# A change to a kernel

A Trainium2 kernel in Tile. Each change is traced through the code before it is run; then its result is given, and at the end why.

## The inputs

From the reference program:

~~~python
D_MODEL = 1024
BATCH = 1
SEQ = 256
DEPTH = 1
SB_HEADS = 8
SB_HEAD_DIM = 64
SB_WIDTH = SB_HEADS * SB_HEAD_DIM
DIFF_HEADS = 4
DIFF_HEAD_DIM = 64
DIFF_V_DIM = 2 * DIFF_HEAD_DIM
DIFF_QK_WIDTH = DIFF_HEADS * 2 * DIFF_HEAD_DIM
DIFF_V_WIDTH = DIFF_HEADS * DIFF_V_DIM
N_BRANCHES = 2
IN_WIDTH = 3 * SB_WIDTH + 2 * DIFF_QK_WIDTH + DIFF_V_WIDTH + N_BRANCHES * D_MODEL
Q_BLOCK = 128
N_EXPERTS = 32
TOP_K = 4
D_EXPERT = D_MODEL
SWIGLU_LIMIT = 7.0
SWIGLU_ALPHA = 1.702
RMS_EPS = 1e-6
N_MOD = 6
kernel_name = 'hybrid_sb_diffattn_moe_block'
_drawn_inputs = setup_inputs
def setup_inputs(seed: int = 0) -> dict:
    key = jax.random.key(seed)
    ks = jax.random.split(key, 24)
    D = D_MODEL
    L = DEPTH
    def nrm(k, shape, std):
        return jax.random.normal(k, shape, jnp.float32) * std
    return {
        'x': nrm(ks[0], (BATCH, SEQ, D), 1.0),
        'c': nrm(ks[1], (BATCH, D), 1.0),
        'w_mod': nrm(ks[2], (L, D, N_MOD * D), 0.5 * D ** -0.5),
        'b_mod': nrm(ks[3], (L, N_MOD * D), 0.01),
        'g_pre_mix': 1.0 + nrm(ks[4], (L, D), 0.05),
        'g_post_mix': 1.0 + nrm(ks[5], (L, D), 0.05),
        'w_in': nrm(ks[6], (L, D, IN_WIDTH), D ** -0.5),
        'lambda_q1': nrm(ks[7], (L, DIFF_HEAD_DIM), 0.1),
        'lambda_k1': nrm(ks[8], (L, DIFF_HEAD_DIM), 0.1),
        'lambda_q2': nrm(ks[9], (L, DIFF_HEAD_DIM), 0.1),
        'lambda_k2': nrm(ks[10], (L, DIFF_HEAD_DIM), 0.1),
        'g_subln': 1.0 + nrm(ks[11], (L, DIFF_V_DIM), 0.05),
        'w_branch_sb': nrm(ks[12], (L, SB_WIDTH, D), SB_WIDTH ** -0.5),
        'w_branch_diff': nrm(ks[13], (L, DIFF_V_WIDTH, D), DIFF_V_WIDTH ** -0.5),
        'w_out': nrm(ks[14], (L, D, D), D ** -0.5),
        'g_pre_ffn': 1.0 + nrm(ks[15], (L, D), 0.05),
        'g_post_ffn': 1.0 + nrm(ks[16], (L, D), 0.05),
        'w_router': nrm(ks[17], (L, D, N_EXPERTS), D ** -0.5),
        'b_router': nrm(ks[18], (L, N_EXPERTS), 0.01),
        'w_gate_up': nrm(ks[19], (L, N_EXPERTS, D, 2 * D_EXPERT), D ** -0.5),
        'b_gate_up': nrm(ks[20], (L, N_EXPERTS, 2 * D_EXPERT), 0.01),
        'w_down': nrm(ks[21], (L, N_EXPERTS, D_EXPERT, D), D_EXPERT ** -0.5),
        'b_down': nrm(ks[22], (L, N_EXPERTS, D), 0.01),
    }
def setup_inputs(seed=0):
    import zlib
    import numpy as np
    out = dict(_drawn_inputs(seed))
    spreads = {}
    factors = {'lambda_k1': 200.0,
     'lambda_q2': 8.0,
     'lambda_k2': 8.0,
     'g_post_ffn': 4.062,
     'b_router': 2.814,
     'b_gate_up': 8.0,
     'b_down': 8.0,
     'lambda_q1': 64.0}
    for name, (base, spread) in spreads.items():
        noise = np.random.default_rng([zlib.crc32(name.encode()), seed]).standard_normal(out[name].shape)
        drawn = base * np.exp(spread * noise) if base else spread * noise
        out[name] = __import__('jax').numpy.asarray(drawn.astype(out[name].dtype))
    for name, factor in factors.items():
        out[name] = (out[name] * factor).astype(out[name].dtype)
    return out
~~~

## The kernel

This version passes the check below. Parts that the changes do not touch are left out, as marked.

~~~python
from contextlib import ExitStack
import concourse.bass as bass
import concourse.tile as tile
from concourse import mybir
from concourse._compat import with_exitstack
FT = mybir.dt.float32
FR = mybir.dt.float32r
I32 = mybir.dt.int32
U32 = mybir.dt.uint32
AF = mybir.ActivationFunctionType
OP = mybir.AluOpType
AX = mybir.AxisListType
PSUM = bass.MemoryType.PSUM
D = 1024
S = 256
NK = D // 128
E = 32
TOPK = 4
EPS = 1e-6
LAM_INIT = 0.2
N_SPLIT = 2
EXP_LN = "natural_log_exp_and_others"
ENGINES = [mybir.EngineType.PE, mybir.EngineType.Activation, mybir.EngineType.DVE, mybir.EngineType.Pool]
FREE = (0, E - 1)
CHUNKS = ((64, 32), (96, 32), (128, 64), (192, 64))
class Slots:
    def __init__(self, nc):
        self.nc = nc
        self.items = []
        self.queue = {}
        self.gone = set()
        self.pools = {}
        self.tiles = {}
        self.parts = {}
        self.halves = {}
        self.behind = {}
        self.issued = 0
    def occupant(self, name, slot):
        self.queue.setdefault(slot, []).append(name)
    def add(self, src, shape, slot, pieces=1):
        self.items.append((src, shape, slot, pieces))
        self.occupant(len(self.items) - 1, slot)
        return len(self.items) - 1
    def ready(self, name, slot):
        q = self.queue[slot]
        at = q.index(name)
        return slot in self.pools and all(o in self.gone for o in q[:at])
    def pump(self):
        while self.issued < len(self.items):
            src, shape, slot, pieces = self.items[self.issued]
            if not self.ready(self.issued, slot):
                return
            t = self.pools[slot].tile([128] + list(shape), FT, name=f"w{slot}", tag=f"w{slot}")
            if not isinstance(src, list):
                src = [src[:, i * shape[0] // pieces:(i + 1) * shape[0] // pieces] for i in range(pieces)]
            n = shape[0] // len(src)
            parts = [(t[:, i * n:(i + 1) * n], part) for i, part in enumerate(src)]
            self.tiles[self.issued] = t
            self.parts[self.issued] = parts
            now = parts[:len(parts) // 2] if self.issued in self.halves else parts
            for i, at in self.halves.items():
                if at == self.issued:
                    now = now + self.parts[i][len(self.parts[i]) // 2:]
            for dst, part in now:
                self.nc.sync.dma_start(dst, part)
            for dst, part in self.behind.get(self.issued, ()):
                self.nc.sync.dma_start(dst, part)
            self.issued += 1
    def data(self, name, slot, shape, dt=FT):
        assert self.ready(name, slot), name
        return self.pools[slot].tile(shape, dt, name=name, tag=f"w{slot}")
    def again(self, i, slot):
        src, shape, _, _ = self.items[i]
        self.tiles[i] = self.pools[slot].tile([128] + list(shape), FT, name=f"w{slot}", tag=f"w{slot}")
        self.nc.gpsimd.dma_start(self.tiles[i], src)
    def done(self, *names):
        self.gone.update(names)
        self.pump()
    def get(self, i):
        return self.tiles[i]
@with_exitstack
def hybrid_layer(ctx: ExitStack, tc: tile.TileContext, x, c, w_mod, b_mod, g_pre_mix, g_post_mix,
# ... lines 83 to 87 left out
    W = Slots(nc)
    def rows_of(src, q, n):
        return src[q * n * 128:(q + 1) * n * 128].rearrange("(k p) f -> p k f", p=128)
    def pairs_of(src, q, n):
        return src[q * n * 128:(q + 1) * n * 128].rearrange("(p k) f -> p k f", k=n)
    def mod_item(g, q, slot, pieces=1):
        c0, width = MODS[g]
        n = 4096 // width
        i_mod.setdefault(g, []).append(W.add(rows_of(w_mod[0, :, c0:c0 + width], q, n), (n, width), slot, pieces))
    def win_item(g, slot, pieces=1):
        i_win.append(W.add(w_in[0, :, g * 512:(g + 1) * 512].rearrange("(k p) f -> p k f", p=128), (8, 512), slot,
                           pieces))
    MODS = {"g": (2048, 1024), "h": (3072, 1024), "s": (4096, 1024), "f": (5120, 1024)}
# ... lines 101 to 113 left out
    W.halves = {i: i_mod["a", 1][0] for i in i_win}
# ... lines 115 to 119 left out
    for name, slot in (("sb", 4), ("df", 5), ("gt", 6), ("yT", 7)):
# ... lines 121 to 126 left out
    def moe_slot():
        return order[(len(W.items) - i_moe) % len(order)]
# ... lines 129 to 135 left out
    early = ctx.enter_context(tc.tile_pool(name="early", bufs=1))
    for slot in range(8):
        W.pools[slot] = early
    keep = ctx.enter_context(tc.tile_pool(name="keep", bufs=1))
    small = ctx.enter_context(tc.tile_pool(name="small", bufs=2))
# ... lines 141 to 144 left out
    xt = tokens.enter_context(tc.tile_pool(name="tokens", bufs=1, side="right")).tile([128, 2, D], FT, name="xt")
# ... lines 146 to 162 left out
    def feature(k, base=0):
        at = base + k // 2 * 256 + k % 2
        return slice(at, at + 255, 2)
    ident = keep.tile([128, 128], FT, name="ident")
# ... lines 167 to 169 left out
    ones = keep.tile([128, 128], FT, name="ones")
    nc.vector.memset(ones, 1.0)
    eps = keep.tile([128, 1], FT, name="eps")
    nc.vector.memset(eps, EPS)
    iota = keep.tile([128, S], FT, name="iota")
    nc.gpsimd.iota(iota, pattern=[[1, S]], base=1, channel_multiplier=0, allow_small_or_imprecise_dtypes=True)
    cols = keep.tile([128, 89], FT, name="cols")
    modc = keep.tile([128, 48], FT, name="modc")
    af = keep.tile([128, NK], FT, name="af")
    bcol = keep.tile([128, E * 16], FT, name="bcol")
    br = keep.tile([128, E], FT, name="br")
    ggf = keep.tile([128, NK], FT, name="ggf")
    comb = keep.tile([128, 2, E], FT, name="comb")
    rank = keep.tile([128, 2, E], FT, name="rank")
    arm = keep.tile([1, E + 1], I32, name="arm")
    cnt = keep.tile([1, E], I32, name="cnt")
    rs = keep.tile([128, 2], FT, name="rs")
    m8 = keep.tile([128, 2, 8], FT, name="m8")
    oh = keep.tile([128, 2, TOPK, E], FT, name="oh")
    msk = keep.tile([128, 2, E], FT, name="msk")
    def col(name, n=NK):
        return cols[:, cuts[name]:cuts[name] + n]
    state_act = {}
    def rstd_of(ssum, n, name, w=1, more=None, out=None):
        r = small.tile([128, w], FT, name=name + "_r") if out is None else out
        bias = eps
        if more is not None:
            bias = small.tile([128, 1], FT, name="rb")
            nc.scalar.activation(bias, more, AF.Identity, bias=eps, scale=1.0 / n)
        nc.scalar.activation(r, ssum, AF.Ln, bias=bias, scale=1.0 / n)
        state_act["exp"] = nc.scalar.activation(r, r, AF.Exp, scale=-0.5)
        return r
    class Mod:
        def __init__(self, g, psp, sbp, mtag, ptag, stag):
            self.g, self.psp, self.sbp, self.ptag, self.stag = g, psp, sbp, ptag, stag
            self.c0, self.width = MODS[g]
            self.w = self.width // 4
            self.ps = psp.tile([128, self.w], FT, name="ps_mod", tag=mtag)
        def step(self, q):
            n = 4096 // self.width
            wt = W.get(i_mod[self.g][q])
            for kk in range(n):
                k = q * n + kk
                for s in range(4):
                    state_act["step"] = mm(self.ps[32 * s:32 * s + 32, :], cact[:, k, :],
                                           wt[:, kk, self.w * s:self.w * (s + 1)],
                                           start=(k == 0), stop=(k == NK - 1), skip_group_check=True)
            W.done(i_mod[self.g][q])
        def spread(self, k):
            wt = W.get(i_mod[self.g][k // 4])[:, k % 4, :]
            if k == 0:
                self.acc = self.sbp.tile([128, self.width], FT, name="mod_acc", tag="macc", bufs=1)
                nc.vector.tensor_scalar(self.acc, wt, sg[:, k:k + 1], None, op0=OP.mult)
            else:
                nc.vector.scalar_tensor_tensor(self.acc, wt, sg[:, k:k + 1], self.acc, op0=OP.mult, op1=OP.add)
            if k % 4 == 3:
                W.done(i_mod[self.g][k // 4])
        def gather_spread(self):
            for s in range(4):
                mm(self.ps[32 * s:32 * s + 32, :], ones[:, :32], self.acc[:, self.w * s:self.w * (s + 1)],
                   start=True, stop=True, skip_group_check=True)
            self.finish()
        def finish(self):
            rw = self.sbp.tile([128, self.w], FT, name="mod_rows", tag=self.stag)
            nc.vector.tensor_copy(rw, self.ps)
            nj = self.w // 128
            pt = self.psp.tile([128, nj, 128], FT, name="ps_modt", tag=self.ptag)
            for j in range(nj):
                at = feature(j) if self.g in ("h", "s") else slice(j * 128, (j + 1) * 128)
                state_act["mod"] = nc.tensor.transpose(pt[:, j, :], rw[:, at], ident)
            m0 = self.c0 // 128
            b0 = cuts["b_mod"] + m0
# ... lines 242 to 245 left out
    def mod(m):
        return modc[:, 8 * m:8 * m + 8]
    def bcast_row(dst, colt, psp, ptag, copy=nc.vector.tensor_copy):
        for h in range(2):
            pb = psp.tile([128, 4, 128], FT, name="ps_bc", tag=ptag)
            for j in range(4):
                k = 4 * h + j
                nc.tensor.transpose(pb[:, j, :], colt[:, k:k + 1].to_broadcast([128, 128]), ident)
            copy(dst[h], pb.rearrange("p a b -> p (a b)"))
    hx = ctx.enter_context(tc.tile_pool(name="hx", bufs=1))
    left = ExitStack()
    mq = left.enter_context(tc.tile_pool(name="mixl", bufs=1))
    dram = ctx.enter_context(tc.tile_pool(name="dram", bufs=1, space=bass.MemoryType.DRAM))
    x1_far = dram.tile([128, 2, D], FT, name="x1_far")
    def late_slot(slot):
        W.pools[slot] = ctx.enter_context(tc.tile_pool(name=f"late{slot}", bufs=1))
        W.pump()
    def close_left():
        left.close()
        late_slot(8)
    with tc.tile_pool(name="mix", bufs=1, side="right") as mp, \
            tc.tile_pool(name="work", bufs=3, side="right") as wk, \
            tc.tile_pool(name="psp", bufs=3, space=PSUM) as psp, tc.tile_pool(name="psa", bufs=4, space=PSUM) as psa, \
            tc.tile_pool(name="psm", bufs=1, space=PSUM) as psm:
        def proj_ps(shape, name):
            return psp.tile(shape, FT, name=name, tag="p")
        def att_ps(shape, name):
            return psa.tile(shape, FT, name=name, tag="a")
        def wk3(shape, name, dt=FT):
            return wk.tile(shape, dt, name=name, tag="tc", bufs=3)
        cact = mp.tile([128, NK, 32], FT, name="cact")
        wra = mp.tile([128, NK, E], FT, name="wra")
        cst = mp.tile([128, E], FT, name="cst")
        sumi = mp.tile([128, E], FT, name="sumi")
        nc.vector.tensor_reduce(sumi, ident.rearrange("p (s e) -> p e s", e=E), AX.X, OP.add)
        wr = mp.tile([128, NK, E], FT, name="wr")
        nuinc = mp.tile([128, 128], FT, name="nuinc")
# ... lines 283 to 285 left out
        ustr = mp.tile([128, 128], FT, name="ustr")
        nc.gpsimd.tensor_tensor(ustr, ones, nuinc, op=OP.add)
        nones = mp.tile([128, 128], FT, name="nones")
        nc.vector.memset(nones, -1.0)
        dist = mp.tile([128, 384], FT, name="dist")
# ... lines 291 to 297 left out
        lv = mp.tile([128, 4, 64], FT, name="lv")
        pc = proj_ps([128, NK], "ps_c")
        nc.tensor.transpose(pc, crow, ident[:8, :8])
        nc.vector.tensor_copy(cols[:, 0:8], pc)
        sg = mp.tile([128, NK], FT, name="sg")
        nc.scalar.activation(sg, col("c"), AF.Exp, scale=-1.0)
        nc.vector.tensor_scalar(sg, sg, 1.0, None, op0=OP.add)
        nc.vector.reciprocal(sg, sg)
        nc.vector.tensor_tensor(sg, sg, col("c"), op=OP.mult)
        nc.vector.tensor_copy(cact, sg[:, :, None].to_broadcast([128, NK, 32]))
        def make_cols():
            pc = proj_ps([128, 128], "ps_c")
            nc.tensor.transpose(pc[:, :81], rows, ident[:81, :81])
            nc.vector.tensor_copy(cols[:, 8:89], pc[:, :81])
            pc2 = proj_ps([128, 2, 12], "ps_c2")
            for j in range(2):
                nc.tensor.transpose(pc2[:, j, :], rows2[:, j:j + 255:2], ident[:12, :12])
            for i, n, at in ((0, 8, cuts["b_mod"] + 24), (8, 4, cuts["g_pre_ffn"])):
                nc.vector.tensor_copy(cols[:, at:at + 2 * n].rearrange("p (s j) -> p j s", j=2), pc2[:, :, i:i + n])
        y1 = first[:, 0:2, :]
        pys = []
        def make_y():
            for t in range(2):
                ss = small.tile([128, 1], FT, name="ss")
                nc.scalar.activation(y1[:, t, :], xt[:, t, :], AF.Square, accum_out=ss)
                r = rstd_of(ss, D, "rx")
                nc.vector.tensor_scalar(y1[:, t, :], xt[:, t, :], r, None, op0=OP.mult)
            for k2 in range(4):
                pys.append(att_ps([128, 2, S], "ps_y"))
# ... lines 327 to 332 left out
        am = mp.tile([128, NK], FT, name="am")
        hT = hx.tile([128, 2, NK, S], FR, name="hT", tag="hT")
        def mod_half(g, half, then=None):
            m = Mod((g, half), psm, wk, "m", "m", "tc")
            m.step(0)
            if then:
                with tc.issue_after(state_act["step"].ins):
                    then()
            m.finish()
        def make_h(half):
            ks = slice(4 * half, 4 * half + 4)
            nc.vector.scalar_tensor_tensor(am[:, ks], mod(1)[:, ks], 1.0, col("g_pre_mix")[:, ks], op0=OP.add,
                                           op1=OP.mult)
            for k in range(4 * half, 4 * half + 4):
                hx = wk3([128, S], "hx")
                nc.scalar.activation(hx, pys[k // 2][:, k % 2, :], AF.Identity, bias=mod(0)[:, k:k + 1],
                                     scale=am[:, k:k + 1])
                nc.vector.tensor_copy(hT[:, 0, k, :], hx)
                state_act["h"] = nc.vector.tensor_tensor(hT[:, 1, k, :], hx, hT[:, 0, k, :].bitcast(FT),
                                                         op=OP.subtract)
        def split(w):
            hi = mq.tile(list(w.shape), FR, name="whi", tag="wh", bufs=N_SPLIT)
            lo = mq.tile(list(w.shape), FR, name="wlo", tag="wl", bufs=N_SPLIT)
            nc.scalar.copy(hi, w)
            nc.vector.tensor_tensor(lo, w, hi.bitcast(FT), op=OP.subtract)
            return hi, lo
        def passes(w_pair, x_pair):
            return ((w_pair[0], x_pair[0]), (w_pair[0], x_pair[1]), (w_pair[1], x_pair[0]))
# ... lines 361 to 384 left out
        def next_quarter():
            split_ahead(N_SPLIT)
            return ready.pop(0)
# ... lines 388 to 402 left out
        def unit_V(g, q, dst):
# ... lines 404 to 406 left out
            for t in range(2):
# ... lines 408 to 413 left out
                if q == 3:
                    nc.scalar.copy(dst[:, t, :], ps)
        def to(dst, scale=None):
            def evac(f0, ps):
                if f0:
                    nc.vector.tensor_scalar(dst[:, f0:f0 + 2, :], ps, scale or 1.0, None, op0=OP.mult)
                else:
                    nc.scalar.activation(dst[:, f0:f0 + 2, :], ps, AF.Copy, scale=scale or 1.0)
            return evac
# ... lines 423 to 444 left out
        def diagonal(t):
            dg = t.rearrange("p (a b) -> p a b", b=128)[:, 0:3:2, :]
            nc.gpsimd.affine_select(out=dg, in_=dg, pattern=[[0, 2], [1, 128]], compare_op=OP.is_gt, fill=0.0,
                                    base=0, channel_multiplier=-1)
        def sb_z(hp):
# ... lines 450 to 457 left out
            for s in range(2):
                ab = wk.tile([128, 384], FT, name="ab", tag="ta", bufs=4)
# ... lines 460 to 462 left out
                rm = wk.tile([128, 384], FT, name="rm", tag="tb", bufs=2)
# ... lines 464 to 467 left out
        def sb_c(hp):
            pzs, rms = sbt[hp]
            aTs = []
            for pz, rm in zip(pzs, rms):
                mm(pz, nuinc, rm, start=False, stop=False, skip_group_check=True)
                mm(pz[:, 128:256], nones, rm[:, 256:384], start=False, stop=True, skip_group_check=True)
                aT = wk3([128, 384], "aT")
                nc.scalar.activation(aT, pz, AF.Exp)
                diagonal(aT)
                aTs.append(aT)
            sbt[hp] = aTs
# ... lines 479 to 492 left out
        lp = mp.tile([128, 2, 64], FT, name="lp")
        ls = mp.tile([128, 2], FT, name="ls")
        lam = mp.tile([128, 1], FT, name="lam")
        gsub = mp.tile([128, 1], FT, name="gsub")
        def find_lambda():
            with tc.issue_after(state_act["h"].ins):
                nc.vector.tensor_tensor(lp, lv[:, 0:4:2, :], lv[:, 1:4:2, :], op=OP.mult)
            nc.vector.tensor_reduce(ls, lp, AX.X, OP.add)
            nc.scalar.activation(ls, ls, AF.Exp)
            nc.vector.tensor_tensor(lam, ls[:, 0:1], ls[:, 1:2], op=OP.subtract)
            nc.vector.tensor_scalar(lam, lam, LAM_INIT, None, op0=OP.add)
            nc.vector.tensor_scalar(gsub, col("g_subln", 1), 1.0 - LAM_INIT, None, op0=OP.mult)
        dft = {}
        cut = (slice(0, 128), slice(128, 384))
        def df_z(h):
            qd, kd, _ = data["df"]
            slope = 2.0 ** (-2.0 * (h + 1))
            mx = small.tile([128, 2, 2], FT, name="mx")
            sm = small.tile([128, 2, 2], FT, name="sm")
# ... lines 512 to 517 left out
            for s in range(2):
                z = wk.tile([128, 384], FT, name="z", tag="ta", bufs=4)
# ... lines 520 to 533 left out
        def df_o(h):
# ... lines 535 to 539 left out
            wT = wk.tile([128, 384], FT, name="wT", tag="tb", bufs=2)
# ... lines 541 to 547 left out
            sd = small.tile([128, 2], FT, name="sd")
# ... lines 549 to 556 left out
        def df_t(h):
            od = dft[h]
            yd = data["yd"]
            pt = att_ps([128, S], "ps_ot")
            for qb in range(2):
                nc.tensor.transpose(pt[:, qb * 128:(qb + 1) * 128], od[:, qb, :], ident)
            nc.scalar.activation(yd[0][:, h, :], pt, AF.Copy, scale=gsub)
            nc.vector.scalar_tensor_tensor(yd[1][:, h, :], pt, gsub, yd[0][:, h, :].bitcast(FT), op0=OP.mult,
                                           op1=OP.subtract)
        mods = {}
        def mod_step(g, k):
            if k == 0:
                mods[g] = Mod(g, psm, wk, "m", "m", "tc")
            mods[g].spread(k)
        def mod_part(g, q):
            if q == 0:
                mods[g] = Mod(g, psm, wk, "m", "m", "tc")
            mods[g].step(q)
            if q == 1:
                mods[g].finish()
        def mod_end(g):
            mods[g].gather_spread()
        def preload_exp_ln():
            nc.scalar.preload_act_table_set(EXP_LN)
        def late_loads():
            with tc.issue_after(state_act["h"].ins):
                nc.gpsimd.dma_start(br, bass.AP(tensor=b_router.tensor, offset=b_router.offset, ap=[[0, 128], [1, E]]))
                nc.gpsimd.dma_start(wr.rearrange("p (q k) e -> p q (k e)", k=2),
                                    w_router[0].rearrange("(q p k) e -> p q (k e)", p=128, k=2))
                for i, src in enumerate((lambda_q1, lambda_k1, lambda_q2, lambda_k2)):
                    nc.gpsimd.dma_start(lv[:, i, :], bass.AP(tensor=src.tensor, offset=src.offset,
                                                             ap=[[0, 128], [1, 64]]))
        after = {}
# ... lines 590 to 595 left out
        before = {0: ((mod_half, "c", 0, make_cols), (make_y,), (mod_half, "a", 0), (make_h, 0)), 2: ((mod_half, "c", 1),),
                  3: ((mod_half, "a", 1),), 4: ((make_h, 1), (late_loads,))}
# ... lines 598 to 612 left out
        gtm = [wk.tile([128, 512], FT, name="gtm", tag="ta", bufs=4) for _ in range(2)]
        ggm = mp.tile([128, NK], FT, name="ggm")
# ... lines 615 to 629 left out
        mg = hx.tile([128, 2, NK, S], FR, name="mg", tag="hT")
# ... lines 631 to 646 left out
        W.done("gt", "yT")
        nc.vector.tensor_tensor(ggf, mod(5), col("g_post_ffn"), op=OP.mult)
        pso, pqs, xTs, tms, sss = {}, {}, {}, {}, {}
        pr = psm.tile([128, 2, E], FT, name="ps_r", tag="m")
        def out_unit(k2, h):
            if k2 == 0:
                for t in range(2):
                    pso[t, h] = att_ps([128, 512], "ps_out")
            wp = next_quarter()
            for t in range(2):
                for kk in range(2):
                    k = 2 * k2 + kk
                    for i, (w, a) in enumerate(passes(wp, (0, 1))):
                        mm(pso[t, h], mg[:, a, k, t * 128:(t + 1) * 128], w[:, kk, :],
                           start=(k == 0 and i == 0), stop=(k == NK - 1 and i == 2), skip_group_check=True)
        ss1 = small.tile([128, 2, 2], FT, name="ss1")
        ss2 = small.tile([128, 2, 2], FT, name="ss2")
        def out_half(t, h):
            if h == 0 and t:
                both = wk.tile([128, 2, 512], FT, name="tm2", tag="macc", bufs=1)
                tms[t, 0], tms[t, 1] = both[:, 0, :], both[:, 1, :]
            elif not t:
                tms[t, h] = wk.tile([128, 512], FT, name="tm", tag="ta", bufs=4)
            sq = wk3([128, 512], "sq")
            nc.scalar.activation(sq, pso[t, h], AF.Square, accum_out=ss1[:, h, t:t + 1])
            nc.vector.tensor_tensor(tms[t, h], pso[t, h], gtm[h], op=OP.mult)
        ro = [None, None]
        def new_x(t, h):
            hs = slice(h * 512, (h + 1) * 512)
            nc.vector.scalar_tensor_tensor(xt[:, t, hs], tms[t, h], ro[t], xt[:, t, hs], op0=OP.mult,
                                           op1=OP.add)
            nc.scalar.activation(pso[t, h], xt[:, t, hs], AF.Square, accum_out=ss2[:, h, t:t + 1])
        def route_T(t, h):
            px = proj_ps([128, 4, 128], "ps_x1")
            for j in range(4):
                k = 4 * h + j
                nc.tensor.transpose(px[:, j, :], xt[:, t, feature(k)], ident)
            xTs[t, h] = wk3([128, 4, 128], "xT")
            if h:
                nc.scalar.copy(xTs[t, h], px)
            else:
                nc.vector.tensor_copy(xTs[t, h], px)
        def route_mm(t, h):
            if h == 0:
                pqs[t] = att_ps([128, 128], "ps_q")
            for s in range(4):
                mm(pqs[t][32 * s:32 * s + 32, :], wra[:, 4 * h + s, :], xTs[t, h][:, s, :], start=(h == 0),
                   stop=(h == 1), skip_group_check=True)
        top = {}
        def route_top(t):
            if t == 0:
                top["lg"] = wk3([128, 2, E], "lg")
                top["ix"] = small.tile([128, 2, 8], U32, name="ix")
            lgs, ix = top["lg"], top["ix"]
            lq = wk3([128, 128], "lq")
            nc.vector.tensor_copy(lq, pqs[t])
            pl = att_ps([128, E], "ps_l")
            mm(pl, lq, sumi, start=True, stop=True)
            nc.vector.scalar_tensor_tensor(lgs[:, t], pl, rs[:, t:t + 1], cst, op0=OP.mult, op1=OP.add)
            nc.vector.max(m8[:, t, :], lgs[:, t])
            nc.vector.max_index(ix[:, t], m8[:, t, :], lgs[:, t])
        def route_rank():
            ixf = small.tile([128, 2, TOPK], FT, name="ixf")
            nc.vector.tensor_scalar(ixf, top["ix"][:, :, :TOPK], 1.0, None, op0=OP.add)
            nc.vector.tensor_tensor(oh.rearrange("p t j e -> p (t j) e"),
                                    iota[:, None, :E].to_broadcast([128, 2 * TOPK, E]),
                                    ixf.rearrange("p t j -> p (t j)")[:, :, None].to_broadcast([128, 2 * TOPK, E]),
                                    op=OP.is_equal)
            state_act["msk"] = nc.vector.tensor_reduce(msk, oh.rearrange("p t j e -> p t e j"), AX.X, OP.add)
            mm(pr.rearrange("p t e -> p (t e)"), ustr, msk.rearrange("p t e -> p (t e)"), start=True, stop=False,
               skip_group_check=True)
            mm(pr[:, 1, :], ones, msk[:, 0, :], start=False, stop=True, skip_group_check=True)
            nc.vector.scalar_tensor_tensor(rank, pr, 1.0, msk, op0=OP.add, op1=OP.mult)
        def normed(t, h, part):
            hs = slice(h * 512, (h + 1) * 512)
            x = xt[:, t, hs].rearrange("p (m j) -> p j m", j=2)
            hi, lo = (xn[:, t, a, hs].rearrange("p (j m) -> p j m", j=2) for a in range(2))
            if part == 0:
                nc.scalar.activation(hi, x, AF.Copy, scale=rs[:, t:t + 1])
            else:
                nc.vector.scalar_tensor_tensor(lo, x, rs[:, t:t + 1], hi.bitcast(FT), op0=OP.mult, op1=OP.subtract)
        for k2 in range(4):
            for h in range(2):
# ... lines 730 to 733 left out
                        if h:
                            ro[t] = rstd_of(ss1[:, 1, t:t + 1], D, "ro", more=ss1[:, 0, t:t + 1])
        close_left()
        for t in range(2):
            for h in range(2):
                new_x(t, h)
            nc.scalar.dma_start(x1_far[:, t, :], xt[:, t, :])
            rstd_of(ss2[:, 1, t:t + 1], D, "rs", more=ss2[:, 0, t:t + 1], out=rs[:, t:t + 1])
        for t in range(2):
            for h in range(2):
                route_T(t, h)
        xn = hx.tile([128, 2, 2, D], FR, name="xn", tag="hT")
        for t in range(2):
# ... lines 747 to 755 left out
        route_rank()
        with tc.issue_after(state_act["msk"].ins):
            for t in range(2):
                normed(t, 1, 1)
# ... lines 760 to 762 left out
    pairs = ctx.enter_context(tc.tile_pool(name="pairs", bufs=1, side="right"))
    mk = ctx.enter_context(tc.tile_pool(name="moe", bufs=1, side="right"))
    wk = ctx.enter_context(tc.tile_pool(name="ework", bufs=1, side="right"))
    aov = mk.tile([128, 256], FT, name="aov")
    rp = mk
    bd = wk.tile([2 * E, 512], FT, name="bd", tag="st_e")
    for h in range(2):
        nc.gpsimd.dma_start(bd[h * E:(h + 1) * E, :], b_down[0, :, h * 512:(h + 1) * 512])
    psy = ctx.enter_context(tc.tile_pool(name="psy", bufs=1, space=PSUM))
    pst = ctx.enter_context(tc.tile_pool(name="pst", bufs=2, space=PSUM))
    yps = [[psy.tile([128, 512], FT, name=f"y{t}{h}") for h in range(2)] for t in range(2)]
    def counts():
        pn = pst.tile([1, E], FT, name="ps_n", tag="t")
        for t in range(2):
            mm(pn, ones[:, 0:1], msk[:, t, :], start=(t == 0), stop=(t == 1))
        cf = wk.tile([1, 3, E + 2], FT, name="cf", tag="so")
        nc.vector.memset(cf, 0.0)
        nc.vector.tensor_copy(cnt, pn)
        nc.vector.tensor_scalar(cf[:, 0, 2:E], pn[:, 1:E - 1], 64.0, None, op0=OP.is_gt)
        nc.vector.scalar_tensor_tensor(cf[:, 1, 0:E], cf[:, 0, 0:E], 2.0, cf[:, 0, 1:E + 1], op0=OP.mult, op1=OP.add)
        nc.vector.tensor_scalar(cf[:, 2, 0:E], pn, 96.0, 4.0, op0=OP.is_gt, op1=OP.mult)
        for e in FREE:
            nc.vector.tensor_scalar(cf[:, 2, e:e + 1], pn[:, e:e + 1], 64.0, 4.0, op0=OP.is_gt, op1=OP.mult)
        nc.vector.tensor_reduce(cf[:, 1, E:E + 1], cf[:, 2, 0:E], AX.X, OP.max)
        nc.vector.tensor_tensor(cf[:, 1, E - 1:E], cf[:, 1, E - 1:E], cf[:, 1, E:E + 1], op=OP.add)
        nc.vector.tensor_copy(arm, cf[:, 1, 0:E + 1])
    def weights():
        pw = rp.tile([128, 2, TOPK], FT, name="pw")
        ng = rp.tile([128, 2], FT, name="ng")
        nc.vector.tensor_scalar(ng, m8[:, :, 0], -1.0, None, op0=OP.mult)
        sm4 = rp.tile([128, 2], FT, name="sm4")
        for t in range(2):
            nc.scalar.activation(pw[:, t, :], m8[:, t, :TOPK], AF.Exp, bias=ng[:, t:t + 1], accum_out=sm4[:, t:t + 1])
        nc.vector.reciprocal(sm4, sm4)
        nc.vector.tensor_tensor(pw, pw, sm4[:, :, None].to_broadcast([128, 2, TOPK]), op=OP.mult)
        for t in range(2):
            nc.vector.tensor_tensor(oh[:, t], oh[:, t], pw[:, t, :, None].to_broadcast([128, TOPK, E]), op=OP.mult)
            nc.vector.tensor_reduce(comb[:, t, :], oh[:, t].rearrange("p j e -> p e j"), AX.X, OP.add)
    psg = ctx.enter_context(tc.tile_pool(name="psg", bufs=1, space=PSUM))
    def modulated(dst, src, k):
        if k % 2:
            nc.scalar.activation(dst, src, AF.Identity, bias=bf[:, k:k + 1], scale=af[:, k:k + 1])
        else:
            nc.vector.tensor_scalar(dst, src, af[:, k:k + 1], bf[:, k:k + 1], op0=OP.mult, op1=OP.add)
    def sorted_feature(k):
        at = k // 4 * 512 + k % 2 * 256 + k % 4 // 2 * 128
        return slice(at, at + 128)
    def gather(experts, s0, C, tag, between=None):
        n = len(experts)
        e0 = experts[0]
        p = wk.tile([128, 2, n, C], FR, name="p", tag="p" if n > 1 else "pwt")
# ... lines 814 to 816 left out
        xe = wk.tile([128, NK, n, C], FT, name="xe", tag=tag)
        w = 2 if n * C > 128 or between else 4
        for k0 in range(0, NK, w):
            px = pst.tile([128, w, n * C], FT, name="ps_x", tag="t")
            for j in range(w):
                for t in range(2):
                    for a in range(2):
                        mm(px[:, j, :], xn[:, t, a, sorted_feature(k0 + j)], p[:, t].rearrange("p a b -> p (a b)"),
                           start=(t == 0 and a == 0), stop=(t == 1 and a == 1))
            for j in range(w):
                k = k0 + j
                modulated(xe[:, k].rearrange("p a b -> p (a b)"), px[:, j, :], k)
            if between and k0:
                between(xe, range(k0 - w, k0))
        return xe
    def scatter_rows(e, s0, tag, C):
        n = 128 // C
        pw = wk.tile([128, 2, n, C], FT, name="pwt", tag="pwt")
        for t in range(2):
            nc.vector.tensor_scalar(pw[:, t], iota[:, None, s0:s0 + C].to_broadcast([128, n, C]),
                                    rank[:, t, e:e + 1], comb[:, t, e:e + 1], op0=OP.is_equal, op1=OP.mult)
        pp = pst.tile([128, S], FT, name="ps_s", tag="t")
        for t in range(2):
            nc.tensor.transpose(pp[:, t * 128:(t + 1) * 128], pw[:, t].rearrange("p a b -> p (a b)"), ident)
        st = wk.tile([128, S], FT, name="st_e", tag=tag)
        nc.scalar.copy(st, pp)
        return st
    def gu_banks(n=2):
        return [psg.tile([128, 512], FT, name="ps_g", tag=f"g{b}") for b in range(n)]
    def up_mm(e, C, xe, release=False, pg=None, ks=range(NK)):
        n = 128 // C
        nb = 4 // n
        if pg is None:
            pg = gu_banks(nb)
        for k in ks:
            wt = W.get(i_gu[e][k // 2])
            for b in range(nb):
                for s in range(n):
                    c0 = s * nb * 512 + b * 512
                    last = mm(pg[b][s * C:(s + 1) * C, :], xe[:, k, :], wt[:, k % 2, c0:c0 + 512],
                              start=(k == 0), stop=(k == NK - 1), skip_group_check=True)
                    if k == ks[0]:
                        state_act["up"] = last
                    state_act["up_end"] = last
            if release and k % 2:
                W.done(i_gu[e][k // 2])
        return pg
    def up_out(pg, b, tag, bufs):
        gu = wk.tile([128, 512], FT, name="gu", tag=tag, bufs=bufs)
        if b % 2:
            nc.vector.tensor_copy(gu, pg[b])
        else:
            nc.scalar.copy(gu, pg[b])
        return gu
    def up_act(e, C, b, gu, act):
        pt = pst.tile([128, 4, 128], FT, name="ps_t", tag="t")
        for j in range(4):
            nc.tensor.transpose(pt[:, j, :], gu[:, j:j + 509:4], ident)
        gate = wk.tile([128, 4, 64], FT, name="gate", tag="gate")
        up = wk.tile([128, 4, 64], FT, name="up", tag="up")
        sig = act[:, 4 * b:4 * b + 4, :]
        for m, dst in enumerate((gate, up)):
            b0 = e * 16 + 8 * m
            if C == 64:
                nc.vector.tensor_tensor(dst, pt[:, :, 64 * m:64 * m + 64],
                                        bcol[:, b0 + 4 * b:b0 + 4 * b + 4, None].to_broadcast([128, 4, 64]),
                                        op=OP.add)
            else:
                bias = bcol[:, b0:b0 + 8].rearrange("p (s j) -> p j s", j=4)
                nc.vector.tensor_tensor(dst.rearrange("p j (s c) -> p j s c", c=C),
                                        pt[:, :, 64 * m:64 * m + 64].rearrange("p j (s c) -> p j s c", c=C),
                                        bias[:, :, :, None].to_broadcast([128, 4, 2, C]), op=OP.add)
        nc.vector.tensor_scalar(gate, gate, 7.0, None, op0=OP.min)
        state_act["sig"] = nc.scalar.activation(sig, gate, AF.Sigmoid, scale=1.702)
        nc.vector.tensor_scalar(up, up, 7.0, -7.0, op0=OP.min, op1=OP.max)
        nc.vector.scalar_tensor_tensor(up, up, 1.0, gate, op0=OP.add, op1=OP.mult)
        nc.vector.tensor_tensor(sig, sig, up, op=OP.mult)
    def down_32(e, act, tag):
        pd = pst.tile([128, 512], FT, name="ps_d", tag="t")
        for k in range(NK):
            wt = W.get(i_dn[e][k // 4])
            a = act[:, k % 4, (k // 4) * 32:(k // 4) * 32 + 32]
            for h in range(2):
                c0 = 64 * h + 32 * (k % 2)
                mm(pd[c0:c0 + 32, :], a, wt[:, k % 4, h * 512:(h + 1) * 512], start=(k < 2), stop=(k >= NK - 2),
                   skip_group_check=True)
        dn = wk.tile([128, 512], FT, name="dn", tag=tag)
        nc.vector.tensor_copy(dn, pd)
        return dn
    def down_mm(e, C, act, first=0, release=False, then=None):
# ... lines 907 to 909 left out
        else:
            pds = [pst.tile([128, 512], FT, name="ps_d", tag="t")] * 2
# ... lines 912 to 923 left out
    def down_64(e, act):
        dn = wk.tile([128, 512], FT, name="dn", tag="guo")
        nc.vector.tensor_copy(dn, down_mm(e, 64, act)[0])
        return dn
    def down(e, release=True, then=None):
        pds = down_mm(e, 64, acts[e], e % 2, release, then)
        if e % 2 == 0:
            dns[e // 2] = pairs.tile([128, 2, 2, 512], FR, name="dn2", tag="dn")
        for h in range(2):
            rows = slice(64 * (h ^ (e % 2)), 64 * (h ^ (e % 2)) + 64)
            hi, lo = (dns[e // 2][rows, h, a, :] for a in range(2))
            weight = wsl[e // 2][rows, h:h + 1]
            state_act["down"] = nc.scalar.activation(hi, pds[h][rows, :], AF.Copy, scale=weight)
            nc.vector.scalar_tensor_tensor(lo, pds[h][rows, :], weight, hi.bitcast(FT), op0=OP.mult, op1=OP.subtract)
    def scatter_pair(e):
        pw = wk.tile([128, 2, 3, 64], FT, name="pw2", tag="pwt")
        for t in range(2):
            for i in range(3):
                nc.vector.tensor_scalar(pw[:, t, i], iota[:, 0:64], rank[:, t, e + i % 2:e + i % 2 + 1],
                                        comb[:, t, e + i % 2:e + i % 2 + 1], op0=OP.is_equal, op1=OP.mult)
        pp = pst.tile([128, 2, S], FT, name="ps_s", tag="t")
        for h in range(2):
            for t in range(2):
                nc.tensor.transpose(pp[:, h, t * 128:(t + 1) * 128],
                                    pw[:, t, h:h + 2].rearrange("p a b -> p (a b)"), ident)
        sts[e // 2] = wk.tile([128, 2, S], FR, name="st2", tag="st_e")
        wsl[e // 2] = wk.tile([128, 2], FT, name="wsl", tag="wsl", bufs=2)
        nc.vector.tensor_reduce(wsl[e // 2], pp, AX.X, OP.add)
        nc.vector.tensor_scalar(sts[e // 2], pp, 0.0, None, op0=OP.is_gt)
    def add_pair(p):
        for t in range(2):
            for h in range(2):
                for a in range(2):
                    mm(yps[t][h], sts[p][:, h, t * 128:(t + 1) * 128], dns[p][:, h, a, :],
                       start=False, stop=False, skip_group_check=True)
    def more_scatter(e, i, a):
        s0, C = CHUNKS[i]
        st = scatter_rows(e, s0, "so", C)
        scatter(down_64(e, a) if C == 64 else down_32(e, a, "guo"), st)
    def scatter(dn, st):
        for t in range(2):
            for h in range(2):
                mm(yps[t][h], st[64 * h:64 * h + 64, t * 128:(t + 1) * 128], dn[64 * h:64 * h + 64, :],
                   start=False, stop=False, skip_group_check=True)
    def scatter_bias():
        c2 = wk.tile([128, 2, 2, E], FT, name="c2", tag="pwt")
        nc.vector.tensor_copy(c2, comb[:, :, None, :].to_broadcast([128, 2, 2, E]))
        pct = pst.tile([2 * E, S], FT, name="ps_ct", tag="t")
        for t in range(2):
            nc.tensor.transpose(pct[:, t * 128:(t + 1) * 128], c2[:, t].rearrange("p a e -> p (a e)"), ident)
        ct = wk.tile([2 * E, S], FT, name="ct", tag="so")
        nc.vector.tensor_copy(ct, pct)
        for t in range(2):
            for h in range(2):
                mm(yps[t][h], ct[h * E:(h + 1) * E, t * 128:(t + 1) * 128], bd[h * E:(h + 1) * E, :], start=True,
                   stop=False, skip_group_check=True)
    ov = aov.rearrange("p (j m) -> p j m", m=64)
    def more_down(e):
        s0, C = CHUNKS[0]
        scatter(down_32(e, ov, "guo"), scatter_rows(e, s0, "so", C))
    def more_up(e):
        s0, C = CHUNKS[0]
        for bank in gu_banks():
            nc.tensor.transpose(bank[:, :128], ident, ident)
        xo = gather([e], s0, C, "xo")[:, :, 0, :]
        pg = up_mm(e, C, xo, pg=[pst.tile([128, 512], FT, name="ps_go", tag="t")])
        up_act(e, C, 0, up_out(pg, 0, "guo", 1), ov)
    def load(t, j):
        return nc.values_load(t[0:1, j:j + 1], engines=ENGINES, min_val=0, max_val=S)
    def rest(e, i):
        s0, C = CHUNKS[i]
        with tc.If(load(cnt, e) > s0):
            xo = gather([e], s0, C, "xo")[:, :, 0, :]
            pg = [pst.tile([128, 512], FT, name="ps_go", tag="t") for _ in range(C // 32)]
            for half in range(2):
                for q in range(2):
                    W.again(i_gu[e][2 * half + q], free_slots[q])
                up_mm(e, C, xo, False, pg, range(4 * half, 4 * half + 4))
            for q in range(2):
                W.again(i_dn[e][q], free_slots[q])
            a = wk.tile([128, C // 8, 64], FT, name="ao", tag="xo")
            for b in range(C // 32):
                up_act(e, C, b, up_out(pg, b, "guo", 1), a)
            st = scatter_rows(e, s0, "so", C)
            scatter(down_64(e, a) if C == 64 else down_32(e, a, "guo"), st)
            if i + 1 < len(CHUNKS):
                rest(e, i + 1)
    def hint(j):
        tc.mark_branch_hint_location(f"more{j}", "LikelyTaken", ENGINES[:1])
    def more(j):
        with tc.If(load(arm, j) > 0, label=f"more{j}"):
            if j > 1:
                with tc.If(load(cnt, j - 1) > 64):
                    more_down(j - 1)
            if j < E - 1:
                with tc.If(load(cnt, j) > 64):
                    more_up(j)
            else:
                for bank in gu_banks():
                    nc.tensor.transpose(bank[:, :128], ident, ident)
                with tc.If(load(arm, E) > 0):
                    streamed = dict(W.tiles)
                    for e in range(E):
                        rest(e, int(e not in FREE))
                    W.tiles = streamed
    last_slots = [W.items[k][2] for k in i_gu[E - 1]]
    free_slots = [W.items[k][2] for k in i_dn[E - 3]]
    quads, gus, acts, sts, wsl, dns = {}, {}, {}, {}, {}, {}
    def gather_quad(j, between=None):
        quads[j // 4] = gather([j, j + 1, j + 2, j + 3], 0, 64, "xe", between)
    def activate(j, b):
        if b == 0:
            acts[j] = wk.tile([128, 8, 64], FT, name="act", tag="act", bufs=2)
        up_act(j, 64, b, gus[j][b], acts[j])
    pgs = []
    def first_up(xe, ks):
        if ks[0] == 0:
            pgs[:] = gu_banks()
        up_mm(0, 64, xe[:, :, 0, :], True, pgs, ks)
    for j in range(E):
        if j == 0:
            gather_quad(0, first_up)
        else:
            if j == 1:
                scatter_bias()
            more(j)
        xe = quads[j // 4][:, :, j % 4, :]
        pg = up_mm(j, 64, xe, True) if j else up_mm(0, 64, xe, True, pgs, range(NK - 2, NK))
        gus[j] = [up_out(pg, b, "gu", 2) for b in range(2)]
        if j < E - 1:
            with tc.issue_after(state_act["up"].ins):
                hint(j + 1)
        if j % 2 and j >= 3:
            with tc.issue_after(state_act["up_end"].ins):
                add_pair((j - 3) // 2)
        if j % 4 == 3 and j < E - 1:
            gather_quad(j + 1)
        if j == E - 1:
            last = W.pools[free_slots[0]].tile([128, 3, D], FT, name="last", tag=f"w{free_slots[0]}")
            x1 = last[:, 0:2, :]
            nc.sync.dma_start(x1, x1_far)
            gtf = last[:, 2, :].rearrange("p (h f) -> p h f", h=2)
            bcast_row([gtf[:, h, :] for h in range(2)], ggf, pst, "t", nc.scalar.copy)
        if j == 0:
            counts()
            weights()
        elif j % 2:
            scatter_pair(j - 1)
        if j:
            down(j - 1, then=lambda b: activate(j, b))
        else:
            for b in range(2):
                activate(0, b)
    with tc.issue_after(state_act["down"].ins), tc.issue_after(state_act["sig"].ins):
        nc.scalar.preload_act_table_set(EXP_LN)
    down(E - 1)
    add_pair((E - 1) // 2)
    for t in range(2):
        ss = small.tile([128, 2], FT, name="sso")
        tmp, sq = (W.pools[i].tile([128, 2, 512], FT, name="fin", tag=f"w{i}") for i in last_slots[2 * t:2 * t + 2])
        for h in range(2):
            nc.scalar.activation(sq[:, h, :], yps[t][h], AF.Square, accum_out=ss[:, h:h + 1])
            nc.vector.tensor_tensor(tmp[:, h, :], yps[t][h], gtf[:, h, :], op=OP.mult)
        r = rstd_of(ss[:, 1:2], D, "rz", more=ss[:, 0:1])
        for h in range(2):
            hs = slice(h * 512, (h + 1) * 512)
            nc.vector.scalar_tensor_tensor(tmp[:, h, :], tmp[:, h, :], r, x1[:, t, hs], op0=OP.mult, op1=OP.add)
            eng = nc.sync if h else nc.scalar
            eng.dma_start(out[0, t * 128:(t + 1) * 128, hs], tmp[:, h, :])
_INS = ['x', 'c', 'w_mod', 'b_mod', 'g_pre_mix', 'g_post_mix', 'w_in', 'lambda_q1', 'lambda_k1', 'lambda_q2',
        'lambda_k2', 'g_subln', 'w_branch_sb', 'w_branch_diff', 'w_out', 'g_pre_ffn', 'g_post_ffn', 'w_router',
        'b_router', 'w_gate_up', 'b_gate_up', 'w_down', 'b_down']
_OUTS = [((1, S, D), 'float32')]
def kernel(**inputs):
# ... lines 1098 to 1104 left out
    for name in _INS:
        a = _np.ascontiguousarray(inputs[name])
        arrays[f"in_{name}_dram"] = a
        args.append(nc.dram_tensor(f"in_{name}_dram", a.shape, _mybir.dt.from_np(a.dtype), kind="ExternalInput").ap())
    for i, (shape, dtype) in enumerate(_OUTS):
        dt = _mybir.dt.from_np(_np.dtype(dtype))
        args.append(nc.dram_tensor(f"out_{i}_dram", shape, dt, kind="ExternalOutput").ap())
    with _tile.TileContext(nc) as tc:
        hybrid_layer(tc, *args)
    r = _run(nc, [arrays], core_ids=[0])
# ... lines 1115 to 1117 left out
~~~

## The check

Each version is built for the chip and then run in the instruction-level simulator with its race detector on. The run must end, and the outputs must be finite and agree with the reference within bounds. A version can fail by a data race, a semaphore race, a deadlock, NaN or inf, wrong values, a read of memory that it has not written, or a refusal by the build. The simulator fills memory that was never written with NaN and refuses most reads of bytes that still belong to an earlier tile. Tile gives a tile its slot at its first write; tiles of one tag take their slots in the order in which the code first writes them, while other ready work may be reordered; a deadlock over slots is found when the kernel is built.

## Change 1, to the kernel above

~~~diff
--- before.py
+++ after.py
@@ -255,8 +255,6 @@
     hx = ctx.enter_context(tc.tile_pool(name="hx", bufs=1))
     left = ExitStack()
     mq = left.enter_context(tc.tile_pool(name="mixl", bufs=1))
-    dram = ctx.enter_context(tc.tile_pool(name="dram", bufs=1, space=bass.MemoryType.DRAM))
-    x1_far = dram.tile([128, 2, D], FT, name="x1_far")
     def late_slot(slot):
         W.pools[slot] = ctx.enter_context(tc.tile_pool(name=f"late{slot}", bufs=1))
         W.pump()
@@ -737,7 +735,6 @@
         for t in range(2):
             for h in range(2):
                 new_x(t, h)
-            nc.scalar.dma_start(x1_far[:, t, :], xt[:, t, :])
             rstd_of(ss2[:, 1, t:t + 1], D, "rs", more=ss2[:, 0, t:t + 1], out=rs[:, t:t + 1])
         for t in range(2):
             for h in range(2):
@@ -1035,6 +1032,25 @@
         if b == 0:
             acts[j] = wk.tile([128, 8, 64], FT, name="act", tag="act", bufs=2)
         up_act(j, 64, b, gus[j][b], acts[j])
+    final = {}
+    def before_last():
+        add_pair((E - 4) // 2)
+        scatter_pair(E - 2)
+    def gate_row():
+        last = W.pools[free_slots[0]].tile([128, 3, D], FT, name="last", tag=f"w{free_slots[0]}")
+        final["x1"] = last[:, 0:2, :]
+        final["gtf"] = last[:, 2, :].rearrange("p (h f) -> p h f", h=2)
+        bcast_row([final["gtf"][:, h, :] for h in range(2)], ggf, pst, "t", nc.scalar.copy)
+    def residual():
+        inv = small.tile([128, 2], FT, name="inv")
+        nc.vector.reciprocal(inv, rs)
+        for t in range(2):
+            for h in range(2):
+                hs = slice(h * 512, (h + 1) * 512)
+                hi, lo = (xn[:, t, a, hs].rearrange("p (j m) -> p m j", j=2).bitcast(FT) for a in range(2))
+                x1 = final["x1"][:, t, hs].rearrange("p (m j) -> p m j", j=2)
+                nc.scalar.activation(x1, hi, AF.Copy, scale=inv[:, t:t + 1])
+                nc.vector.scalar_tensor_tensor(x1, lo, inv[:, t:t + 1], x1, op0=OP.mult, op1=OP.add)
     pgs = []
     def first_up(xe, ks):
         if ks[0] == 0:
@@ -1046,28 +1062,34 @@
         else:
             if j == 1:
                 scatter_bias()
+            if j == E - 1:
+                before_last()
             more(j)
         xe = quads[j // 4][:, :, j % 4, :]
-        pg = up_mm(j, 64, xe, True) if j else up_mm(0, 64, xe, True, pgs, range(NK - 2, NK))
+        if j == 0:
+            pg = up_mm(0, 64, xe, True, pgs, range(NK - 2, NK))
+        elif j < E - 1:
+            pg = up_mm(j, 64, xe, True)
+        else:
+            pg = up_mm(j, 64, xe, True, None, range(NK - 2))
+            with tc.issue_after(state_act["up_end"].ins):
+                gate_row()
+            up_mm(j, 64, xe, True, pg, range(NK - 2, NK))
         gus[j] = [up_out(pg, b, "gu", 2) for b in range(2)]
         if j < E - 1:
             with tc.issue_after(state_act["up"].ins):
                 hint(j + 1)
-        if j % 2 and j >= 3:
+        if j % 2 and 3 <= j < E - 1:
             with tc.issue_after(state_act["up_end"].ins):
                 add_pair((j - 3) // 2)
         if j % 4 == 3 and j < E - 1:
             gather_quad(j + 1)
         if j == E - 1:
-            last = W.pools[free_slots[0]].tile([128, 3, D], FT, name="last", tag=f"w{free_slots[0]}")
-            x1 = last[:, 0:2, :]
-            nc.sync.dma_start(x1, x1_far)
-            gtf = last[:, 2, :].rearrange("p (h f) -> p h f", h=2)
-            bcast_row([gtf[:, h, :] for h in range(2)], ggf, pst, "t", nc.scalar.copy)
+            residual()
         if j == 0:
             counts()
             weights()
-        elif j % 2:
+        elif j % 2 and j < E - 1:
             scatter_pair(j - 1)
         if j:
             down(j - 1, then=lambda b: activate(j, b))
@@ -1083,11 +1105,11 @@
         tmp, sq = (W.pools[i].tile([128, 2, 512], FT, name="fin", tag=f"w{i}") for i in last_slots[2 * t:2 * t + 2])
         for h in range(2):
             nc.scalar.activation(sq[:, h, :], yps[t][h], AF.Square, accum_out=ss[:, h:h + 1])
-            nc.vector.tensor_tensor(tmp[:, h, :], yps[t][h], gtf[:, h, :], op=OP.mult)
+            nc.vector.tensor_tensor(tmp[:, h, :], yps[t][h], final["gtf"][:, h, :], op=OP.mult)
         r = rstd_of(ss[:, 1:2], D, "rz", more=ss[:, 0:1])
         for h in range(2):
             hs = slice(h * 512, (h + 1) * 512)
-            nc.vector.scalar_tensor_tensor(tmp[:, h, :], tmp[:, h, :], r, x1[:, t, hs], op0=OP.mult, op1=OP.add)
+            nc.vector.scalar_tensor_tensor(tmp[:, h, :], tmp[:, h, :], r, final["x1"][:, t, hs], op0=OP.mult, op1=OP.add)
             eng = nc.sync if h else nc.scalar
             eng.dma_start(out[0, t * 128:(t + 1) * 128, hs], tmp[:, h, :])
 _INS = ['x', 'c', 'w_mod', 'b_mod', 'g_pre_mix', 'g_post_mix', 'w_in', 'lambda_q1', 'lambda_k1', 'lambda_q2',
~~~

### Trace

1. The diff, in order.
 - The DRAM pool `dram` and tile `x1_far` go.
 - The store `nc.scalar.dma_start(x1_far[:, t, :], xt[:, t, :])` goes.
 - New helpers: `before_last` (`add_pair(14)`, `scatter_pair(30)`), `gate_row` (tile `last`, 12 KiB, tag of `free_slots[0]`, two `pst` tiles) and `residual` (`inv` in `small`; reads `xn`, `rs`; writes `x1`).
 - `before_last()` runs ahead of `more(31)`.
 - `up_mm(31)` is split into k 0..5 and 6..7, with `gate_row` between.
 - The old `add_pair` and `scatter_pair` calls skip j = 31, and the load of `x1` becomes `residual()`.
 - The tail reads `final["gtf"]` and `final["x1"]`.

2. Does `xn` still hold x1 at j = 31? It is in pool `hx`, entered on `ctx`, tag `hT`, bufs 1. The printed tiles of that tag are `hT`, `mg` and `xn`, and `xn` is the last. `gather` inside `rest` at `more(31)` still reads it. Every column is written: `gather` reads `sorted_feature(k)` for k 0..7, both t and both a. That is 8 × 128 = 1024 columns, so an unwritten part would already be refused when `gather` reads it. The unprinted lines around `normed` are not needed for this.

3. Is the permutation undone? `normed` takes x as `"p (m j) -> p j m"` and stores as `"p (j m) -> p j m"`, so within a half the stored column j*256+m holds feature 2m+j. `residual` views the store as `"p (j m) -> p m j"` and `x1` as `"p (m j) -> p m j"`. Element (m, j) reads column j*256+m and writes 2m+j. First, m=0, j=0: 0 to 0. Middle, m=100, j=1: 356 to 201. Last, m=255, j=1: 511 to 511. All agree.

4. Is the value right? hi is round(x·rs) and lo is round(x·rs − hi), both FR. So (hi + lo)·(1/rs) gives x with the loss of one rounded remainder, far below the size of x. The scale is `rs[:, t:t+1]` in both parts. The affine terms `af` and `bf` enter the expert inputs only in `modulated`, after the gather, so `xn` is free of them. `rs` is in `keep`, is written by `rstd_of(..., out=rs[...])`, and no later printed line writes it. It is exp of a finite number, so positive, and the reciprocal is finite. x1 is what the removed store saved: `xt` after both `new_x` calls, the same bytes that `normed` reads.

5. Are the new operands legal? `reciprocal` is [128,2] in SBUF. The activation is Copy with a [128,1] scale, as `normed` uses. Its input has steps 1 and 256 on [256,2], which is a plain free-dimension pattern. The `scalar_tensor_tensor` has inputs `lo` and `x1`, both starting at partition 0, so the unequal-quadrant hang of the Trainium skill's VectorE page has no first party. Output and `x1` input are the same pattern, element for element. `bitcast(FT)` keeps 4 bytes; `normed` does it on a rearranged view, though one with inner step 1. Here the inner step is 256, and with an unchanged element size no count or step has to change. ScalarE writes x1 and VectorE then reads it. That is a dependency through one tile, which Tile tracks.

6. Are `add_pair(14)` operands present earlier? (E−4)//2 = 14. `sts[14]` comes from `scatter_pair(28)` at j = 29. `dns[14]` comes from `down(28)` at j = 29 and `down(29)` at j = 30. Both precede j = 31 in code. `scatter_bias` opened the `yps` banks with start=True at j = 1, and this add has start=False. At j = 29, the last odd trip under the new condition, `add_pair(13)` runs, so pairs 0..13, 14 and finally 15 are each added once.

7. Does `scatter_pair(30)` ahead of `more(31)` jam a tag? `st2` takes `st_e`, bufs 1. Its previous tile `sts[14]` has its last read in `add_pair(14)`, written just before. Inside `more`, `scatter_rows` is called with tag `"so"`, never `st_e`, so `sts[15]` may stay live until `add_pair(15)`. `wsl` has two buffers: `wsl[13]` was last read in `down(27)`, while `wsl[14]` was last read in `down(29)`. `pw2` takes `pwt` and is read only by its transposes, so the single-expert `p` and `pwt` in the branches get it after them. `pp` is released by the reduce and the compare. `dns[15]` is first written in `down(30)`, after `add_pair(14)` has read the old `dn`. All these waits point backwards.

8. Does the split `up_mm` count right? First call: k 0..5, start at k = 0, `W.done` on parts 0, 1 and 2. Second: k 6, 7, same `pg`, stop at k = 7, `W.done` on part 3. Nothing touches `g0` or `g1` between; `gate_row` uses `pst`. The `pb` tiles are separate banks from `pg`, so their transposes cannot clear the accumulation's written-bits. The PSUM page ties that clearing to the bank, and two live tiles do not share one.

9. Can `gate_row` deadlock over slots? Each `pb` (2 KiB, `pst` tag t, two buffers) is freed by a ScalarE copy into `last`, which needs slot `free_slots[0]`. If an item of expert 31's down weights sat there, `down(31)` would be behind it and a cycle would arise. But `rest(31)` inside `more(31)` first-writes `W.again(..., free_slots[q])`, before any `up_mm(31)` or `down(31)`. That slot therefore must already be free, and those tiles have their last read inside the branch. So `last` gets its slot. The NoSync edge puts the transposes behind the k = 5 matmul, which waits for none of them. `ggf` was written in the mixing phase. `gate_row` runs before `residual` in code, so `final["x1"]` exists.

10. Space: `inv` adds 2 × 32 = 64 bytes to `small`. MoE phase in bytes, beside the 16384-byte slots: `hx` 16384, `keep` about 7104, `small` about 1000, `pairs` 8192, `mk` 1120, `ework` 29248. The sum is about 63048. The slots come on top of that, and 64 bytes likely fit. Unprinted lines may hold another late slot or tile, and the mixing-phase total cannot be formed, so a narrow doubt stays there.

11. What goes with the removed blocks? The store read `xt` on ScalarE's queue and the load waited for it; both go together, leaving no reader of `x1_far` in the printed code. The first write of `last` is now the ScalarE copy, which Tile makes wait for the slot's last readers. The removed load was also the only old writer of `x1`. `residual` covers t 0, 1 and h 0, 1, all 2048 columns, before the tail reads them.

12. Weighing: no fault was met. The riskiest new access is the strided read of `xn` in `residual`. It closes by the `normed` line `rearrange("p (j m) -> p j m", j=2)`, which it inverts, and by `hx` staying open. Next is the earlier use of `last` and `st_e`, closed by `W.again` in `rest` and by `add_pair(14)` going first. Remaining doubt is space in the unprinted mixing phase and the view's bitcast. The forecast is a pass.

Verdict before the run: it passes the check (chance of passing: 88 in 100).

### Result

The version passed the check. It also gave the right result on a Trainium2 chip.

## Why change 1 passed

A near version deadlocked:

~~~text
DeadlockException: Deadlock detected!
Tile w4_11754 (needed by I-11629, BassTileConditionalBlock from kernel.py::1011) is waiting for a slot of tag 'w4' (without tag= or offset=, a tile's tag is its name) of pool 'early' (bufs=1); all of that tag's slots are held by last_11587.
If the tiles on a line above must be live at the same time, raise bufs= for their tag or give some of them another tag.
  line 1125, in kernel: with _tile.TileContext(nc) as tc:
~~~

From that version to this one:

~~~diff
--- before.py
+++ after.py
@@ -1036,9 +1036,10 @@
     def before_last():
         add_pair((E - 4) // 2)
+        scatter_pair(E - 2)
+    def gate_row():
         last = W.pools[free_slots[0]].tile([128, 3, D], FT, name="last", tag=f"w{free_slots[0]}")
         final["x1"] = last[:, 0:2, :]
         final["gtf"] = last[:, 2, :].rearrange("p (h f) -> p h f", h=2)
         bcast_row([final["gtf"][:, h, :] for h in range(2)], ggf, pst, "t", nc.scalar.copy)
-        scatter_pair(E - 2)
     def residual():
         inv = small.tile([128, 2], FT, name="inv")
@@ -1066,5 +1067,13 @@
             more(j)
         xe = quads[j // 4][:, :, j % 4, :]
-        pg = up_mm(j, 64, xe, True) if j else up_mm(0, 64, xe, True, pgs, range(NK - 2, NK))
+        if j == 0:
+            pg = up_mm(0, 64, xe, True, pgs, range(NK - 2, NK))
+        elif j < E - 1:
+            pg = up_mm(j, 64, xe, True)
+        else:
+            pg = up_mm(j, 64, xe, True, None, range(NK - 2))
+            with tc.issue_after(state_act["up_end"].ins):
+                gate_row()
+            up_mm(j, 64, xe, True, pg, range(NK - 2, NK))
         gus[j] = [up_out(pg, b, "gu", 2) for b in range(2)]
         if j < E - 1:
~~~

The risk was slot order. `last` takes the tag of `free_slots[0]`, and the tail reads it to the end through `final["x1"]` and `final["gtf"]`. Inside `more(31)`, `rest` takes the same tag with `W.again(i_gu[e][2 * half + q], free_slots[q])`.

The near version built `last` in `before_last()`, ahead of `more(j)`. The message says so: `w4_11754`, needed by a `BassTileConditionalBlock`, waits for tag `w4` of pool `early` (bufs=1), held by `last_11587`. The block could never start, while the readers that would release `last` stand after it.

Hunk 1 moves that tile into `gate_row`. Hunk 2 calls it between the two parts of `up_mm(31)`, after `more(31)`, so the branch's tiles come first and `last` waits on readers already issued. The rule comes from the stated slot order and the message: tiles of one tag take slots in code order, and with bufs=1 a tile must not still be held where a conditional block takes the same tag, if the tile's last reader has to stand after that block. Leaving `scatter_pair(E - 2)` ahead of `more(31)` is safe, because `rest` uses tag `so`, not `st_e`.

The rebuilt x1 holds because `residual` inverts the order `normed` stores, and `xn` is the last printed `hT` tile. The simulator and the chip runs both agree.

The trace in hindsight. The forecast was right. Step 9 decided it: it asked about a slot cycle and closed it with `W.again(..., free_slots[q])` coming before `gate_row`, the order the near version had reversed. Steps 3 and 4 close the value risk, and step 7 closes the early `st_e` use. The recount of step 10 gives `ework` 29248 and `mk` 1120. That step rested on unprinted lines for the slot count and for the mixing phase. The result settles its space doubt and step 5's doubt about the bitcast on an inner step of 256.

To carry over. When a change moves the first write of a long-lived tile that borrows a single-buffer tag, check whether any conditional block between that write and the tile's last reader takes the same tag.
